# A change to a kernel

A Trainium2 kernel in Tile for eight cores. Each change is traced through the code before it is run; then its result is given, and at the end why.

## The inputs

From the reference program:

~~~python
D_MODEL = 1024
BATCH = 1
SEQ = 1024
DEPTH = 1
FOX_HEADS = 8
FOX_DIM = 64
FOX_W = FOX_HEADS * FOX_DIM
DSA_HEADS = 8
DSA_DIM = 64
DSA_W = DSA_HEADS * DSA_DIM
IDX_HEADS = 8
IDX_DIM = 64
TOPK_MAX = 256
D_FF = 2816
QB = 128
ALPHA = (2.0 * DEPTH) ** 0.25
BETA = (8.0 * DEPTH) ** -0.25
LN_EPS = 1e-5
NEG_INF = -1e30
IDX_SCALE = (IDX_HEADS ** -0.5) * (IDX_DIM ** -0.5)
IN_WIDTHS = (FOX_W, FOX_W, FOX_W, FOX_HEADS,
             DSA_W, DSA_W, DSA_W, IDX_HEADS * IDX_DIM, IDX_DIM, IDX_HEADS,
             D_MODEL, D_MODEL)
IN_SCALES = (1.0, 1.0, BETA, 1.0,
             1.0, 1.0, BETA, 1.0, 1.0, 1.0,
             1.0, 1.0)
N_IN = sum(IN_WIDTHS)
kernel_name = "fox_dsa_gated_hybrid_deepnorm"
_drawn_inputs = setup_float32
def setup_float32(seed: int = 0) -> dict:
    key = jax.random.key(0)
    keys = jax.random.split(key, 32)
    f32 = jnp.float32
    def nrm(k, shape, fan_in, scale=1.0):
        return jax.random.normal(k, shape, f32) * (scale * fan_in ** -0.5)
    x = jax.random.normal(keys[0], (BATCH, SEQ, D_MODEL), f32)
    in_keys = jax.random.split(keys[1], len(IN_WIDTHS))
    w_in = jnp.concatenate(
        [nrm(kk, (DEPTH, D_MODEL, w), D_MODEL, s)
         for kk, w, s in zip(in_keys, IN_WIDTHS, IN_SCALES)], axis=-1)
    b_forget = jax.random.uniform(keys[2], (DEPTH, FOX_HEADS), f32, 1.0, 6.0)
    w_branch_a = nrm(keys[3], (DEPTH, FOX_W, D_MODEL), FOX_W)
    w_branch_b = nrm(keys[4], (DEPTH, DSA_W, D_MODEL), DSA_W)
    w_out = nrm(keys[5], (DEPTH, D_MODEL, D_MODEL), D_MODEL, BETA)
    ln1_g = 1.0 + 0.02 * jax.random.normal(keys[6], (DEPTH, D_MODEL), f32)
    ln1_b = 0.02 * jax.random.normal(keys[7], (DEPTH, D_MODEL), f32)
    w_ffn_in = nrm(keys[8], (DEPTH, D_MODEL, 2 * D_FF), D_MODEL, BETA)
    w_ffn_out = nrm(keys[9], (DEPTH, D_FF, D_MODEL), D_FF, BETA)
    ln2_g = 1.0 + 0.02 * jax.random.normal(keys[10], (DEPTH, D_MODEL), f32)
    ln2_b = 0.02 * jax.random.normal(keys[11], (DEPTH, D_MODEL), f32)
    return {"x": x, "w_in": w_in, "b_forget": b_forget,
            "w_branch_a": w_branch_a, "w_branch_b": w_branch_b, "w_out": w_out,
            "ln1_g": ln1_g, "ln1_b": ln1_b,
            "w_ffn_in": w_ffn_in, "w_ffn_out": w_ffn_out,
            "ln2_g": ln2_g, "ln2_b": ln2_b}
def setup_float32(seed=0):
    import zlib
    import numpy as np
    out = dict(_drawn_inputs(seed))
    spreads = {}
    factors = {'ln1_g': 2.732, 'ln1_b': 2.854, 'ln2_g': 2.926, 'ln2_b': 2.83}
    for name, (base, spread) in spreads.items():
        noise = np.random.default_rng([zlib.crc32(name.encode()), seed]).standard_normal(out[name].shape)
        drawn = base * np.exp(spread * noise) if base else spread * noise
        out[name] = __import__('jax').numpy.asarray(drawn.astype(out[name].dtype))
    for name, factor in factors.items():
        out[name] = (out[name] * factor).astype(out[name].dtype)
    return out
def setup_inputs():
    return {k: jnp.asarray(v).astype(jnp.bfloat16) for k, v in setup_float32(0).items()}
~~~

## The kernel

This version passes the check below.

~~~python
import numpy as np
import ml_dtypes
import concourse.tile as tile
import concourse.bass as bass
from concourse import mybir
BF = mybir.dt.bfloat16
F32 = mybir.dt.float32
ACT = mybir.ActivationFunctionType
ALU = mybir.AluOpType
AX = mybir.AxisListType
NEG = -1e30
BIG = 2.0 ** 64
ALPHA = 2.0 ** 0.25
LN_EPS = 1e-5
NTRI = 9
PV_ORDER = (0, 2, 3, 4, 5, 6, 7, 1)
O_FQ, O_FK, O_FV, O_FL = 0, 512, 1024, 1536
O_DQ, O_DK, O_DV = 1544, 2056, 2568
O_IQ, O_IK, O_IW, O_GA = 3080, 3592, 3656, 3664
def input_shard_spec():
    return {}
def _tables():
    bf = ml_dtypes.bfloat16
    i = np.arange(128)
    ident = np.eye(128, dtype=np.float32)
    tri_q = np.where(i[None, :] > i[:, None], NEG, 0.0)
    tri_k = np.where(i[:, None] > i[None, :], NEG, 0.0)
    ones = np.ones((128, 128))
    cbf = np.concatenate([ident, tri_q, np.full((128, 128), NEG), tri_k, 2048.0 * ident], axis=1).astype(bf)
    pow3 = np.broadcast_to(3.0 ** np.arange(NTRI + 1), (128, NTRI + 1))
    cf = np.concatenate([(i[:, None] <= i[None, :]).astype(np.float32), ones, pow3], axis=1).astype(np.float32)
    k = np.arange(1024)
    p = np.arange(128)
    causal = np.zeros((8, 128, 1024), np.float32)
    alibi = np.zeros((8, 2, 1024), np.float32)
    for c in range(8):
        q = 256 * (3 - p // 32) + 32 * c + p % 32
        causal[c] = np.where(k[None, :] > q[:, None], NEG, 0.0)
        slope = 2.0 ** -(c + 1.0)
        alibi[c, 0] = slope * (8 * (k // 8))
        alibi[c, 1] = slope * (k % 8)
    return cbf, cf, causal.astype(bf), alibi.astype(bf)
def kernel(tc, ins, outs):
    nc = tc.nc
    V, S, T, G = nc.vector, nc.scalar, nc.tensor, nc.gpsimd
    GROUP = [list(range(8))]
    cbf_d, cf_d, causal_d, alibi_d = [
        nc.inline_tensor(a, name=n) for a, n in zip(_tables(), ("cbf", "cf", "causal", "alibi"))
    ]
    x, w_in, out = ins["x"][0], ins["w_in"][0], outs[0][0]
    pid = nc.sync.partition_id()
    with (
        tc.tile_pool(name="big", bufs=1) as big,
        tc.tile_pool(name="misc", bufs=1) as misc,
        tc.tile_pool(name="two", bufs=2) as two,
        tc.tile_pool(name="pb", bufs=2, space=bass.MemoryType.PSUM) as pb,
        tc.tile_pool(name="psm", bufs=4, space=bass.MemoryType.PSUM) as psm,
    ):
        A, B, C = 0, 90112, 135168
        xc = big.tile([128, 1024], BF, name="xc", offset=A)
        xcT = big.tile([128, 8, 128], BF, name="xcT", offset=A + 2048)
        junk = big.tile([128, 512], BF, name="junk", offset=A + 4096)
        wA = big.tile([128, 8, 128], BF, name="wA", offset=A + 16384)
        wB = big.tile([128, 8, 128], BF, name="wB", offset=A + 18432)
        wv = big.tile([128, 8, 129], BF, name="wv", offset=A + 20480)
        w_idx = big.tile([128, 8, 584], BF, name="w_idx", offset=A + 22656)
        wdq = big.tile([128, 8, 512], BF, name="wdq", offset=A + 32000)
        wg = big.tile([128, 8, 2048], BF, name="wg", offset=A + 40192)
        PT = big.tile([128, 8, 1024], BF, name="PT", offset=A + 72960)
        xT = big.tile([128, 8, 8, 128], BF, name="xT", offset=B)
        Kd = big.tile([128, 8, 1024], BF, name="Kd", offset=B + 16384)
        Vd = big.tile([128, 8, 8, 65], BF, name="Vd", offset=B + 32768)
        score = big.tile([128, 1024], F32, name="score", offset=C)
        scr = big.tile([128, 1024], F32, name="scr", offset=C + 4096)
        Ac = big.tile([128, 1024], BF, name="Ac", offset=C + 8192)
        Nb = big.tile([128, 1024], BF, name="Nb", offset=C + 10240)
        cb = big.tile([128, 1024], BF, name="cb", offset=C + 12288)
        diw = big.tile([128, 8, 128], BF, name="diw", offset=C + 14336)
        iqT = big.tile([128, 8, 128], BF, name="iqT", offset=C + 16384)
        ikT = big.tile([128, 8, 128], BF, name="ikT", offset=C + 18432)
        dksrc = big.tile([66, 1024], BF, name="dksrc", offset=C + 20480)
        dvsrc = big.tile([128, 8, 65], BF, name="dvsrc", offset=C + 22528)
        Rs = [big.tile([128, 1024], BF, name=f"R{i}", offset=C + 24576 + 2048 * i) for i in range(2)]
        iks = big.tile([64, 128], BF, name="iks", offset=C + 28672)
        def behind(a, b):
            tc.add_manual_dep(a.ins, b.ins.name, mybir.DependencyInfo(mybir.DependencyClass.NoSync, mybir.DependencyReason.DATA), reason="order")
        def after(a, b):
            tc.add_manual_dep(a.ins, b.ins.name, mybir.DependencyInfo(mybir.DependencyClass.Sync, mybir.DependencyReason.DATA), reason="order")
        cbf = misc.tile([128, 640], BF, name="cbf")
        cf = misc.tile([128, 256 + NTRI + 1], F32, name="cf")
        ident, tri_q, _, tri_k, ident2k = [cbf[:, i * 128:(i + 1) * 128] for i in range(5)]
        neg_tri_k = cbf[:, 256:512]
        triU, ones_f, pow3 = cf[:, 0:128], cf[:, 128:256], cf[:, 256:257 + NTRI]
        xr = misc.tile([128, 1024], BF, name="xr")
        def wsl(lo, n):
            return w_in[:, lo:lo + n].rearrange("(k p) c -> p k c", p=128)
        def whead(lo, n=64):
            return w_in[:, bass.ds(pid * 64 + lo, n)].rearrange("(k p) c -> p k c", p=128)
        S.preload_act_table_set("natural_log_exp_and_others")
        dma = nc.sync.dma_start
        V.memset(junk[:], 0.0)
        def warm(n):
            ps = psm.tile([128, 512], F32, name="jk", tag="s")
            for _ in range(n):
                T.matmul(ps[:], junk[:, 0:128], junk[:], start=True, stop=True)
        warm(9)
        xv = x.rearrange("(j c r) d -> j c r d", j=4, c=8)
        S.dma_start(out=cbf[:], in_=cbf_d[:, :])
        S.dma_start(out=w_idx[:, :, 512:584], in_=w_in[:, O_IK:O_IK + 72].rearrange("(k p) c -> p k c", p=128))
        for g in range(4):
            dma(out=xr[32 * g:32 * g + 32, :], in_=xv[3 - g, bass.ds(pid, 1), :, :].rearrange("o r d -> (o r) d"))
        for c0 in (0, 256):
            dma(out=w_idx[:, :, c0:c0 + 256], in_=w_in[:, O_IQ + c0:O_IQ + c0 + 256].rearrange("(k p) c -> p k c", p=128))
        dma(out=xc[:], in_=x[bass.ds(pid * 128, 128), :])
        G.memset(ikT[64:128], 0.0)
        G.memset(iqT[64:128], 0.0)
        flip = [0]
        def evac(out, in_, scale=None):
            flip[0] ^= 1
            if flip[0]:
                if scale is None:
                    V.tensor_copy(out, in_)
                else:
                    V.tensor_scalar(out, in_, scale, None, ALU.mult)
            else:
                S.activation(out, in_, ACT.Copy, scale=1.0 if scale is None else scale)
        def transpose_rows(dst, src, n, scale=None):
            ps = psm.tile([128, n, 128], BF, name="tp", tag="s")
            for k in range(n):
                T.transpose(ps[:, k, :], src[:, k * 128:(k + 1) * 128], ident)
            evac(dst, ps[:], scale)
        xrT = misc.tile([128, 8, 128], BF, name="xrT")
        for h in range(2):
            transpose_rows(xrT[:, 4 * h:4 * h + 4, :], xr[:, 512 * h:512 * h + 512], 4)
        warm(2)
        ps = psm.tile([72, 128], F32, name="ikp", tag="s")
        for k in range(8):
            T.matmul(ps[:], w_idx[:, k, 512:584], xrT[:, k, :], start=k == 0, stop=k == 7)
        V.tensor_copy(iks[:], ps[0:64, :])
        ps = psm.tile([128, 8], F32, name="iwp", tag="s")
        for k in range(8):
            T.matmul(ps[:], xrT[:, k, :], w_idx[:, k, 576:584], start=k == 0, stop=k == 7)
        iw = misc.tile([128, 8], F32, name="iw")
        V.tensor_copy(iw[:], ps[:])
        for h in range(8):
            dgate = V.tensor_scalar(diw[:, h, :], ident, iw[:, h:h + 1], None, ALU.mult)
        iqv = iqT[0:64].rearrange("p (m two) r -> p m two r", two=2)
        for mh in range(2):
            ps = psm.tile([128, 2, 128], F32, name="iqp", tag="s")
            for m in range(2):
                for k in range(8):
                    c0 = (2 * mh + m) * 128
                    T.matmul(ps[:, m, :], w_idx[:, k, c0:c0 + 128], xrT[:, k, :], start=k == 0, stop=k == 7)
            S.copy(iqv[:, 2 * mh:2 * mh + 2, 1, :], ps[64:128])
            V.tensor_copy(iqv[:, 2 * mh:2 * mh + 2, 0, :], ps[0:64])
        transpose_rows(xcT[:], xc[:], 8)
        with tc.collective(replica_groups=GROUP, shared_outs=[ikT[0:64], xT[:]], sems=2) as cc:
            inc = [cc.remote_dma_broadcast_einops(ikT[0:64], iks[:], remote_sem=cc.sems[0], repeat="R p f -> S p R f")]
            trig = cc.last_trigger
            inc.append(cc.remote_dma_broadcast_einops(xT[:].rearrange("p t k f -> p t (k f)"), xcT[:].rearrange("p k f -> p (k f)"),
                                                  remote_sem=cc.sems[1], repeat="R p f -> S p R f"))
            cc.wait_inc(cc.sems[0], inc[0], acquire=[ikT[0:64]])
            cc.wait_inc(cc.sems[1], inc[1], acquire=[xT[:]])
        def late(ap, v):
            behind(G.memset(ap, v), trig)
        Vf = misc.tile([128, 8, 65], BF, name="Vf")
        late(Vf[:, :, 64:65], 2.0)
        late(dvsrc[:, :, 64:65], 2.0)
        Qf = misc.tile([128, 1024], BF, name="Qf", tag="qf")
        Kf = misc.tile([128, 1024], BF, name="Kf", tag="kf")
        late(Qf[64:128, :], 0.0)
        late(Qf[64:66, :], 1.0)
        late(Kf[64:128, :], 0.0)
        late(Kf[96:97, :], 1.0)
        for t in range(4, 8):
            w = 128 - 32 * (t // 2)
            late(PT[:, t, :].rearrange("p (c q) -> p c q", c=8)[:, :, w:96], 0.0)
        Qd = misc.tile([128, 8, 128], BF, name="Qd")
        late(Qd[64:128, :, :], 0.0)
        late(Qd[64:66, :, :], -1.0 / BIG)
        late(Kd[64:128, :, :], 0.0)
        ikv = ikT[:].rearrange("p c (g r) -> p g c r", g=4)[:, ::-1]
        def idx_scores(h):
            out = []
            for n in range(2):
                ps = psm.tile([128, 512], F32, name="ixp", tag="s")
                out.append((ps, T.matmul(ps[:], iqT[:, h, :], ikv[:, 2 * n:2 * n + 2], start=True, stop=True)))
            return out
        acc = pb.tile([128, 1024], F32, name="acc", tag="b")
        isc = {0: idx_scores(0), 1: idx_scores(1)}
        gate = isc[0][0][1]
        for h in range(8):
            R = Rs[h % 2]
            S.activation(R[:, 0:512], isc[h][0][0][:], ACT.Relu)
            lastR = V.tensor_scalar(R[:, 512:1024], isc[h][1][0][:], 0.0, None, ALU.max)
            for n in range(2):
                lastidx = T.matmul(acc[:, n * 512:(n + 1) * 512], diw[:, h, :], R[:, n * 512:(n + 1) * 512], start=h == 0, stop=h == 7)
            if h + 2 < 8:
                isc[h + 2] = idx_scores(h + 2)
        for o, i in ((wA[:, :, 64:128], whead(O_DK)), (wA[:, :, 0:64], whead(O_FK)), (wv[:, :, 0:64], whead(O_FV)), (wv[:, :, 64:128], whead(O_DV)),
                     (wv[:, :, 128:129], w_in[:, bass.ds(pid + O_FL, 1)].rearrange("(k p) c -> p k c", p=128))):
            after(dma(out=o, in_=i), dgate)
        after(dma(out=cb[:], in_=causal_d[bass.ds(pid, 1), :, :].rearrange("o r d -> (o r) d")), gate)
        after(dma(out=cf[:], in_=cf_d[:, :]), gate)
        after(dma(out=dksrc[64:66, :], in_=alibi_d[bass.ds(pid, 1), :, :].rearrange("o r d -> (o r) d")), gate)
        after(dma(out=wB[:], in_=whead(O_FQ, 128)), gate)
        bfor = misc.tile([128, 1], BF, name="bfor")
        after(dma(out=bfor[:], in_=ins["b_forget"][0:1, bass.ds(pid, 1)].to_broadcast([128, 1])), gate)
        after(dma(out=wdq[:], in_=wsl(O_DQ, 512)), gate)
        for i in range(4):
            wgl = dma(out=wg[:, :, i * 512:(i + 1) * 512], in_=wsl(O_GA + i * 512, 512))
            after(wgl, gate)
        hi0 = misc.tile([128, 1], F32, name="hi0")
        nlo = misc.tile([128, 1], F32, name="nlo")
        V.tensor_tensor_reduce(score[:], acc[:], cb[:], 1.0, -3e38, ALU.add, ALU.max, hi0[:])
        V.tensor_tensor_reduce(scr[:], cb[:], acc[:], 1.0, -3e38, ALU.subtract, ALU.max, nlo[:])
        rng = misc.tile([128, 1], F32, name="rng")
        SC = misc.tile([128, NTRI + 1], F32, name="SC")
        NS = misc.tile([128, NTRI + 1], F32, name="NS")
        cnt = misc.tile([128, NTRI + 1], F32, name="cnt")
        sgn = misc.tile([128, NTRI], F32, name="sgn")
        tb = misc.tile([128, NTRI + 1, 2], F32, name="tb")
        cst = misc.tile([128, NTRI, 2], F32, name="cst")
        hh = misc.tile([128, NTRI, 2], F32, name="hh")
        V.tensor_scalar(nlo[:], nlo[:], 0.0, None, ALU.max)
        V.scalar_tensor_tensor(rng[:], hi0[:], 0.0, nlo[:], ALU.max, ALU.add)
        V.tensor_scalar(rng[:], rng[:], 1.0001, 1e-30, ALU.mult, ALU.add)
        V.reciprocal(rng[:], rng[:])
        V.tensor_scalar(SC[:], pow3, rng[:], None, ALU.mult)
        V.scalar_tensor_tensor(rng[:], nlo[:], -1.0, rng[:], ALU.mult, ALU.mult)
        V.tensor_scalar(tb[:, 0, 0:1], rng[:], 1.0 / 3, None, ALU.add)
        V.tensor_scalar(tb[:, 0, 1:2], rng[:], 2.0 / 3, None, ALU.add)
        V.tensor_scalar(NS[:], SC[:], -1.0, None, ALU.mult)
        cmpv = scr[:].bitcast(BF)[:, 0:1024]
        for n in range(NTRI):
            last = n == NTRI - 1
            S.activation(Ac[:], score[:], ACT.Sign, bias=tb[:, n, 1:2], scale=NS[:, n:n + 1], accum_out=sgn[:, n:n + 1])
            V.scalar_tensor_tensor(cmpv, score[:], SC[:, n:n + 1], tb[:, n, 0:1].to_broadcast([128, 1024]),
                                   ALU.mult, ALU.is_ge, cnt[:, n:n + 1])
            for i, o in enumerate((-1.05, 0.05) if last else (-2.0 / 3, -1.0 / 3)):
                G.tensor_scalar(cst[:, n, i:i + 1], tb[:, n, 0:1], 3.0, o, ALU.mult, ALU.add)
            V.scalar_tensor_tensor(hh[:, n, :], sgn[:, n:n + 1].to_broadcast([128, 2]), 512.5, cst[:, n, :], ALU.is_le, ALU.add)
            V.scalar_tensor_tensor(tb[:, n + 1, :], cnt[:, n:n + 1].to_broadcast([128, 2]), 255.5, hh[:, n, :], ALU.is_ge, ALU.add)
        MB = misc.tile([128, 1024], BF, name="MB")
        V.tensor_scalar(Ac[:], score[:], SC[:, NTRI:NTRI + 1], tb[:, NTRI, 0:1], ALU.mult, ALU.is_lt)
        V.scalar_tensor_tensor(Nb[:], score[:], SC[:, NTRI:NTRI + 1], tb[:, NTRI, 1:2].to_broadcast([128, 1024]),
                               ALU.mult, ALU.is_le, cnt[:, NTRI:NTRI + 1])
        def proj_pair(w):
            ps = pb.tile([128, 1024], F32, name="ps", tag="b")
            for n in range(2):
                for k in range(8):
                    behind(T.matmul(ps[:, n * 512:(n + 1) * 512], w[:, k, :], xT[:, 4 * n:4 * n + 4, k, :], start=k == 0, stop=k == 7), lastidx)
            return ps
        fl = misc.tile([128, 8], F32, name="fl")
        for t0, nt in ((0, 3), (3, 3), (6, 2)):
            ps = psm.tile([128, nt, 129], F32, name="vp", tag="s")
            for t in range(nt):
                for k in range(8):
                    behind(T.matmul(ps[:, t, :], xT[:, t0 + t, k, :], wv[:, k, :], start=k == 0, stop=k == 7), lastidx)
            with tc.high_priority():
                V.tensor_copy(fl[:, t0:t0 + nt].unsqueeze(2), ps[:, :, 128:129])
                S.copy(dvsrc[:, t0:t0 + nt, 0:64], ps[:, :, 64:128])
                V.tensor_copy(Vf[:, t0:t0 + nt, 0:64], ps[:, :, 0:64])
        psk = proj_pair(wA)
        S.copy(dksrc[0:64, :], psk[64:128, :])
        with tc.collective(replica_groups=GROUP, shared_outs=[Kd[0:66], Vd[:]], sems=1) as cc:
            (recv,) = cc.sems
            inc = cc.remote_dma_broadcast_einops(Kd[0:66], dksrc[:], remote_sem=recv, repeat="R p f -> S p R f")
            inc += cc.remote_dma_broadcast_einops(
                Vd[:].rearrange("p h t d -> p h (t d)"), dvsrc[:].rearrange("p t d -> p (t d)"),
                remote_sem=recv, repeat="R p f -> S p R f")
            cc.wait_inc(recv, inc, acquire=[Kd[0:66], Vd[:]])
        ps = proj_pair(wB)
        S.activation(Qf[0:64, :], ps[0:64, :], ACT.Copy, scale=0.125)
        with tc.high_priority():
            e = misc.tile([128, 8], F32, name="e")
            r = misc.tile([128, 8], F32, name="r")
            L = misc.tile([128, 8], F32, name="L")
            Lp = misc.tile([128, 2, 8], F32, name="Lp")
            bff = misc.tile([128, 2], F32, name="bff")
            G.tensor_copy(bff[:, 0:1], bfor[:])
            G.tensor_scalar(bff[:, 1:2], bfor[:], -1.0, None, ALU.mult)
            S.activation(e[:], fl[:], ACT.Abs, bias=bff[:, 0:1])
            S.activation(r[:], fl[:], ACT.Relu, bias=bff[:, 1:2], scale=-1.0)
            S.activation(e[:], e[:], ACT.Exp, scale=-1.0)
            lnop = S.activation(e[:], e[:], ACT.Ln, bias=1.0)
            G.tensor_tensor(L[:], r[:], e[:], ALU.add)
            G.memset(Lp[:, 0, 0:1], 0.0)
            G.tensor_copy(Lp[:, 0, 1:8], L[:, 0:7])
            for i, d in enumerate((1, 2, 4)):
                a, b = Lp[:, i % 2], Lp[:, (i + 1) % 2]
                G.tensor_copy(b[:, 0:d], a[:, 0:d])
                G.tensor_tensor(b[:, d:8], a[:, d:8], a[:, 0:8 - d], ALU.add)
            ps = psm.tile([128, 8], F32, name="cps", tag="s")
            T.matmul(ps[:], triU, L[:], start=True, stop=False)
            T.matmul(ps[:], ones_f, Lp[:, 1], start=False, stop=True)
            negc = misc.tile([128, 8], F32, name="negc")
            S.copy(negc[:], ps[:])
            chl = misc.tile([128, 8, 2], BF, name="chl")
            G.tensor_copy(chl[:, :, 0], negc[:])
            G.tensor_tensor(negc[:], negc[:], chl[:, :, 0], ALU.subtract)
            G.tensor_copy(chl[:, :, 1], negc[:])
            G.tensor_tensor(negc[:], negc[:], chl[:, :, 1], ALU.subtract)
            for t in range(8):
                T.matmul(psk[64:66, t * 128:(t + 1) * 128], chl[:, t, :], ident, start=True, stop=True, tile_position=(0, 64))
            S.copy(Kf[0:66, :], psk[0:66, :])
        ps = psm.tile([128, 4, 128], F32, name="dqp", tag="s")
        for m in range(4):
            for k in range(8):
                T.matmul(ps[:, m, :], wdq[:, k, m * 128:(m + 1) * 128], xrT[:, k, :], start=k == 0, stop=k == 7)
        qdv = Qd[0:64].rearrange("p (m two) r -> p m two r", two=2)
        S.activation(qdv[:, :, 0, :], ps[0:64], ACT.Copy, scale=-0.125 / BIG)
        S.activation(qdv[:, :, 1, :], ps[64:128], ACT.Copy, scale=-0.125 / BIG)
        tg = [misc.tile([128, 8, 128], BF, name=f"tg{i}") for i in range(2)]
        nm = misc.tile([128, 8], BF, name="nm")
        def gate_part(q):
            br, mh = q // 2, q % 2
            ps = psm.tile([128, 4, 128], F32, name="gp", tag="s")
            for m in range(4):
                c0 = br * 1024 + mh * 512 + m * 128
                for k in range(8):
                    T.matmul(ps[:, m, :], wg[:, k, c0:c0 + 128], xrT[:, k, :], start=k == 0, stop=k == 7)
            after(S.activation(tg[br][:, 4 * mh:4 * mh + 4, :], ps[:], ACT.Tanh, scale=0.5), lnop)
        def fox_max(i):
            n = (i + 1) * 128
            ps = pb.tile([128, 1024], F32, name="ps", tag="b") if n > 512 else psm.tile([128, 512], F32, name="ps5", tag="s")
            for lo in range(0, n, 512):
                hi = min(n, lo + 512)
                T.matmul(ps[:, lo:hi], Qf[:, i * 128:n], Kf[:, lo:hi], start=True, stop=hi < n)
            T.matmul(ps[:, n - 128:n], ident, tri_q, start=False, stop=True)
            V.reduce_max(nm[:, i:i + 1], ps[:, 0:n], axis=AX.X, negate=True)
        for i in range(8):
            fox_max(i)
            if 2 <= i < 6:
                gate_part(i - 2)
        ps = pb.tile([128, 1024], F32, name="ps", tag="b")
        for i in range(8):
            T.matmul(ps[96:97, i * 128:(i + 1) * 128], nm[:, i:i + 1], ident, start=True, stop=True, tile_position=(0, 96))
        S.copy(Qf[96:97, :], ps[96:97, :])
        V.tensor_tensor_scan(scr[:], Ac[:], Nb[:], cnt[:, NTRI:NTRI + 1], ALU.add, ALU.subtract)
        lev = pb.tile([128, 1024], F32, name="lev", tag="b")
        for n in range(2):
            sl = slice(n * 512, (n + 1) * 512)
            T.matmul(lev[:, sl], ident2k, Ac[:, sl], start=True, stop=False)
            T.matmul(lev[:, sl], ident2k, Nb[:, sl], start=False, stop=True)
        tk = V.scalar_tensor_tensor(MB[:], scr[:], 1280.5, lev[:], ALU.add, ALU.is_le)
        def dsa_scores(h):
            ps = pb.tile([128, 1024], F32, name="ps", tag="b")
            for n in range(2):
                T.matmul(ps[:, n * 512:(n + 1) * 512], Qd[:, h, :], Kd[:, h, n * 512:(n + 1) * 512], start=True, stop=True)
            return ps
        def fox_probs(t):
            q0 = 256 * (t // 2)
            if t < 4:
                ps, b0 = pb.tile([128, 1024], F32, name="ps", tag="b"), 0
            else:
                ps, b0 = psm.tile([128, 512], F32, name="ps5", tag="s"), 512
            for lo, hi in ((q0, 512), (max(512, q0), 1024)):
                if lo >= hi:
                    continue
                diag = lo <= t * 128 < hi
                T.matmul(ps[:, lo - b0:hi - b0], Kf[:, t * 128:(t + 1) * 128], Qf[:, lo:hi], start=True, stop=not diag)
                if diag and t % 2:
                    T.matmul(ps[:, q0 - b0:q0 - b0 + 256], ident, neg_tri_k, start=False, stop=True)
                elif diag:
                    T.matmul(ps[:, q0 - b0:q0 - b0 + 128], ident, tri_k, start=False, stop=True)
            nj = 4 - t // 2
            S.activation(PT[:, t].rearrange("p (c g r) -> p g c r", c=8, g=4)[:, 0:nj][:, ::-1],
                         ps[:, q0 - b0:1024 - b0].rearrange("p (j c r) -> p j c r", j=nj, c=8), ACT.Exp, bias=negc[:, t:t + 1])
        sps = {}
        for t in range(8):
            fox_probs(t)
            if t == 3:
                sps[0] = dsa_scores(0)
        oasrc = misc.tile([128, 8, 64], BF, name="oasrc")
        oarcv = misc.tile([128, 8, 64], BF, name="oarcv")
        ra = misc.tile([128, 8], F32, name="ra")
        def normalize(dst, ps, r, b):
            pv = ps[:].rearrange("p (c d) -> p c d", d=65)
            V.reciprocal(r[:, 4 * b:4 * b + 4], pv[:, :, 64])
            V.tensor_tensor(dst[:, 4 * b:4 * b + 4, :], pv[:, :, 0:64],
                            r[:, 4 * b:4 * b + 4].unsqueeze(2).to_broadcast([128, 4, 64]), ALU.mult)
        def fox_out():
            for b in range(2):
                ps = psm.tile([128, 260], F32, name="fpv", tag="s")
                for c in range(4 * b, 4 * b + 4):
                    o0 = (c % 4) * 65
                    for t in PV_ORDER:
                        w = 128 if t < 2 else 96
                        T.matmul(ps[0:w, o0:o0 + 65], PT[:, t, c * 128:c * 128 + w], Vf[:, t, :], start=t == 0, stop=t == 1)
                normalize(oasrc, ps, ra, b)
            with tc.collective(replica_groups=GROUP, shared_outs=[oarcv[:]], sems=1) as cc:
                (recv,) = cc.sems
                inc = cc.remote_dma_broadcast_einops(oarcv[:], oasrc[:], remote_sem=recv, rearrange="R P S F -> S P R F")
                cc.wait_inc(recv, inc, acquire=[oarcv[:]])
        wa = big.tile([128, 4, 1024], BF, name="wa", offset=C)
        wb = big.tile([128, 4, 1024], BF, name="wb", offset=C + 8192)
        wo = big.tile([128, 8, 1024], BF, name="wo", offset=C + 16384)
        lnr = [misc.tile([128, 1024], BF, name=f"lnr{i}", tag=t) for i, t in enumerate(("qf", "kf", "l2", "l3"))]
        win = [big.tile([128, 8, 2, 512 if i < 5 else 256], BF, name=f"win{i}", offset=A + 16384 * i) for i in range(6)]
        prev = [wgl, wgl]
        def chain(out, in_):
            d = dma(out=out, in_=in_)
            after(d, prev[-2])
            prev.append(d)
        def load_win(i):
            w = 512 if i < 5 else 256
            for half in range(2):
                c0 = half * 2816 + i * 512
                chain(win[i][:, :, half, :], ins["w_ffn_in"][0][:, c0:c0 + w].rearrange("(k p) c -> p k c", p=128))
        load_win(0)
        chain(wo[:, 0:4, :], ins["w_out"][0, 0:512].rearrange("(k p) c -> p k c", p=128))
        chain(wo[:, 4:8, :], ins["w_out"][0, 512:1024].rearrange("(k p) c -> p k c", p=128))
        load_win(1)
        chain(wa[:], ins["w_branch_a"][0].rearrange("(k p) c -> p k c", p=128))
        chain(wb[:], ins["w_branch_b"][0].rearrange("(k p) c -> p k c", p=128))
        load_win(2)
        load_win(3)
        for i, n in enumerate(("ln1_g", "ln1_b", "ln2_g", "ln2_b")):
            chain(lnr[i][:], ins[n][0:1, :].to_broadcast([128, 1024]))
        load_win(4)
        load_win(5)
        oaT = misc.tile([128, 4, 128], BF, name="oaT")
        obT = misc.tile([128, 4, 128], BF, name="obT")
        mg = [big.tile([128, 4, 128], F32, name=f"mg{i}", offset=B + 12288 + 2048 * i) for i in range(2)]
        mt = [big.tile([128, 4, 128], F32, name=f"mt{i}", offset=B + 8192 + 2048 * i) for i in range(2)]
        def branch(oT, w, n):
            ps = psm.tile([128, 4, 128], F32, name="bp", tag="s")
            for m in range(4):
                for k in range(4):
                    c0 = n * 512 + m * 128
                    T.matmul(ps[:, m, :], w[:, k, c0:c0 + 128], oT[:, k, :], start=k == 0, stop=k == 3)
            return ps
        mx = misc.tile([128, 8], F32, name="mx")
        Ps = [misc.tile([128, 1024], BF, name=f"P{i}") for i in range(2)]
        Phs = [big.tile([128, 832], BF, name=f"Ph{i}", offset=B + 4096 + 1664 * i) for i in range(2)]
        pso = [None, None]
        ob = misc.tile([128, 8, 64], BF, name="ob")
        rb = misc.tile([128, 8], F32, name="rb")
        scds = [big.tile([128, 1024], F32, name="scd0", offset=B + 8192), big.tile([128, 1024], F32, name="scd1", offset=B)]
        def dsa_pv(h):
            Ph, o0 = Phs[h % 2], (h % 4) * 65
            if h % 4 == 0:
                pso[h // 4] = psm.tile([128, 260], F32, name="pso", tag="s")
            po = pso[h // 4]
            for t in PV_ORDER:
                w = 128 if t < 2 else 96
                o = 128 * t if t < 2 else 96 * t + 64
                T.matmul(po[0:w, o0:o0 + 65], Ph[:, o:o + w], Vd[:, h, t, :], start=t == 0, stop=t == 1)
        def dsa_norm(b):
            normalize(ob, pso[b], rb, b)
        def dsa_tr(b):
            transpose_rows(obT[:, 2 * b:2 * b + 2, :], ob[:, 4 * b:4 * b + 4, :].rearrange("p h d -> p (h d)"), 2)
        sps[1] = dsa_scores(1)
        for h in range(8):
            scd, P, Ph = scds[h % 2], Ps[h % 2], Phs[h % 2]
            V.tensor_tensor_reduce(scd[:], sps[h][:], MB[:], BIG, 3e38, ALU.add, ALU.min, mx[:, h:h + 1])
            lastexp = S.activation(P[:], scd[:], ACT.Exp, bias=mx[:, h:h + 1], scale=-1.0)
            if h + 2 < 8:
                sps[h + 2] = dsa_scores(h + 2)
            for half in range(2):
                ps = psm.tile([128, 512], BF, name="ptp", tag="s")
                for t in range(4 * half, 4 * half + 4):
                    w = 128 if t < 2 else 96
                    o = (128 * t if t < 2 else 96 * t + 64) - 448 * half
                    T.transpose(ps[:, o:o + w], P[0:w, t * 128:(t + 1) * 128], ident[0:w, 0:w])
                if half == 0:
                    V.tensor_copy(Ph[:, 0:448], ps[:, 0:448])
                else:
                    S.copy(Ph[:, 448:832], ps[:, 0:384])
            if h == 0:
                fox_out()
            if h:
                dsa_pv(h - 1)
            if h == 5:
                dsa_norm(0)
                transpose_rows(oaT[:], oarcv[:].rearrange("p h d -> p (h d)"), 4)
            if h >= 6:
                n = h - 6
                ps = branch(oaT, wa, n)
                V.scalar_tensor_tensor(mg[n][:], tg[0][:, 4 * n:4 * n + 4, :], 1.0, ps[:], ALU.add, ALU.mult)
        dsa_pv(7)
        after(S.preload_act_table_set("silu_and_others"), lastexp)
        dsa_tr(0)
        dsa_norm(1)
        dsa_tr(1)
        mT = misc.tile([128, 8, 128], BF, name="mT", tag="mo")
        for n in range(2):
            ps = branch(obT, wb, n)
            V.scalar_tensor_tensor(mt[n][:], tg[1][:, 4 * n:4 * n + 4, :], 1.0, ps[:], ALU.add, ALU.mult)
            V.tensor_add(mT[:, 4 * n:4 * n + 4, :], mg[n][:], mt[n][:])
        def layer_stats(zt, tagn):
            st = misc.tile([128, 2, 6], F32, name=f"st{tagn}")
            mv = misc.tile([128, 2], F32, name=f"mv{tagn}")
            rs = misc.tile([128, 1], F32, name=f"rs{tagn}")
            for n in range(2):
                V.bn_stats(st[:, n, :], zt[:, n * 512:(n + 1) * 512])
            V.bn_aggr(mv[:], st[:].rearrange("p a b -> p (a b)"))
            V.tensor_scalar(rs[:], mv[:, 1:2], LN_EPS, None, ALU.add)
            G.tensor_tensor(rs[:], rs[:], mhalf[:], ALU.pow)
            return mv, rs
        mhalf = misc.tile([128, 1], F32, name="mhalf")
        G.memset(mhalf[:], -0.5)
        g1c = misc.tile([128, 8], F32, name="g1c")
        b1c = misc.tile([128, 8], F32, name="b1c")
        lnb = misc.tile([128, 2, 8], BF, name="lnb")
        with nc.allow_non_contiguous_dma("layer norm vectors"):
            after(G.dma_start(out=lnb[:, 0, :], in_=ins["ln1_g"][0].rearrange("(k p) -> p k", p=128)), gate)
            after(G.dma_start(out=lnb[:, 1, :], in_=ins["ln1_b"][0].rearrange("(k p) -> p k", p=128)), gate)
        behind(V.tensor_copy(g1c[:], lnb[:, 0, :]), tk)
        behind(V.tensor_copy(b1c[:], lnb[:, 1, :]), tk)
        z1 = big.tile([128, 1024], F32, name="z1", offset=C + 12288)
        pso2 = [psm.tile([128, 512], F32, name="wop", tag="s") for _ in range(2)]
        for kh in range(2):
            for n in range(2):
                sl = slice(n * 512, (n + 1) * 512)
                for k in range(4 * kh, 4 * kh + 4):
                    T.matmul(pso2[n][:], mT[:, k, :], wo[:, k, sl], start=k == 0, stop=k == 7)
        for n in range(2):
            sl = slice(n * 512, (n + 1) * 512)
            V.scalar_tensor_tensor(z1[:, sl], xr[:, sl], ALPHA, pso2[n][:], ALU.mult, ALU.add)
        mv, rs = layer_stats(z1, "1")
        y1 = misc.tile([128, 1024], BF, name="y1", tag="my")
        V.tensor_scalar(y1[:], z1[:], mv[:, 0:1], rs[:], ALU.subtract, ALU.mult)
        x1T = big.tile([128, 8, 128], BF, name="x1T", offset=C)
        x1a = big.tile([128, 1024], F32, name="x1a", offset=C + 2048)
        hT = big.tile([128, 22, 128], BF, name="hT", offset=C + 6144)
        every = [big.tile([128, 8, 512], BF, name=f"every{i}", offset=C + 12288 + 8192 * i) for i in range(2)]
        for half in range(2):
            ps = psm.tile([128, 4, 128], BF, name="tp", tag="s")
            for k in range(4 * half, 4 * half + 4):
                T.transpose(ps[:, k - 4 * half, :], y1[:, k * 128:(k + 1) * 128], ident)
            for k in range(4 * half, 4 * half + 4):
                if half:
                    S.activation(x1T[:, k, :], ps[:, k - 4, :], ACT.Identity, bias=b1c[:, k:k + 1], scale=g1c[:, k:k + 1])
                else:
                    x1e = V.tensor_scalar(x1T[:, k, :], ps[:, k, :], g1c[:, k:k + 1], b1c[:, k:k + 1], ALU.mult, ALU.add)
        wf2 = big.tile([128, 22, 1024], BF, name="wf2", offset=B)
        for k0, k1 in ((8, 12), (12, 17), (17, 22), (0, 4), (4, 8)):
            chain(wf2[:, k0:k1, :], ins["w_ffn_out"][0, 128 * k0:128 * k1, :].rearrange("(k p) c -> p k c", p=128))
        psy = [psm.tile([128, 512], F32, name="psy", tag="s") for _ in range(2)]
        for i in range(6):
            w = 512 if i < 5 else 256
            m = w // 128
            ps = pb.tile([128, 2, 4, 128], F32, name="ps", tag="b")
            for half in range(2):
                for j in range(m):
                    for k in range(8):
                        T.matmul(ps[:, half, j, :], win[i][:, k, half, j * 128:(j + 1) * 128], x1T[:, k, :], start=k == 0, stop=k == 7)
            sg = two.tile([128, 4, 128], BF, name="sg")
            S.activation(sg[:, 0:m], ps[:, 0, 0:m], ACT.Silu)
            V.tensor_tensor(hT[:, 4 * i:4 * i + m, :], sg[:, 0:m], ps[:, 1, 0:m], ALU.mult)
        for n in range(2):
            sl = slice(n * 512, (n + 1) * 512)
            for k in (*range(8, 22), *range(8)):
                T.matmul(psy[n][:], hT[:, k, :], wf2[:, k, sl], start=k == 8, stop=k == 7)
        behind(V.tensor_tensor(x1a[:], y1[:], lnr[0][:], ALU.mult), x1e)
        V.tensor_tensor(x1a[:], x1a[:], lnr[1][:], ALU.add)
        z2 = x1a
        for n in range(2):
            sl = slice(n * 512, (n + 1) * 512)
            V.scalar_tensor_tensor(z2[:, sl], x1a[:, sl], ALPHA, psy[n][:], ALU.mult, ALU.add)
        mv, rs = layer_stats(z2, "2")
        yo = misc.tile([128, 1024], BF, name="yo", tag="mo")
        ov = out.rearrange("(j c r) d -> j r c d", j=4, c=8)
        for n in range(2):
            sl = slice(n * 512, (n + 1) * 512)
            V.scalar_tensor_tensor(z2[:, sl], z2[:, sl], mv[:, 0:1], lnr[2][:, sl], ALU.subtract, ALU.mult)
            V.scalar_tensor_tensor(yo[:, sl], z2[:, sl], rs[:], lnr[3][:, sl], ALU.mult, ALU.add)
        with tc.collective(replica_groups=GROUP, shared_outs=[e[:] for e in every], sems=2) as cc:
            incs = [cc.remote_dma_broadcast_einops(every[n][:], yo[:, n * 512:(n + 1) * 512], remote_sem=cc.sems[n], repeat="R p f -> S p R f") for n in range(2)]
            for n in range(2):
                cc.wait_inc(cc.sems[n], incs[n], acquire=[every[n][:]])
        for n in range(2):
            for g in range(4):
                (nc.sync if g % 2 else nc.scalar).dma_start(out=ov[3 - g, :, :, n * 512:(n + 1) * 512], in_=every[n][32 * g:32 * g + 32])
~~~

## The check

Each version is built for the chip and then run in the instruction-level simulator with its race detector on. The run must end, and the outputs must be finite and agree with the reference within bounds. A version can fail by a data race, a semaphore race, a deadlock, NaN or inf, wrong values, a read of memory that it has not written, or a refusal by the build. The simulator fills memory that was never written with NaN and refuses most reads of bytes that still belong to an earlier tile. Tile gives a tile its slot at its first write; tiles of one tag take their slots in the order in which the code first writes them, while other ready work may be reordered; a deadlock over slots is found when the kernel is built. The race detector takes semaphore waits and drains, with what follows from them, as order. Queue order serves between TensorE's matmuls and transposes, except in the row-tile case below; on another engine it does not order a compute instruction's write after an earlier compute instruction's read, whatever the distance. It also counts as data races, when nothing orders them, two engines on one PSUM bank and 32-partition quadrant, reads included; two matmuls from different row tiles of one tiling mode into one bank and quadrant; and two Pool instructions in which different Q7 cores both read or both write the same 16 partitions, the cores being counted from each operand's start partition. A wait on an engine's compute instruction covers its earlier compute instructions. Most reads of SBUF or PSUM bytes last written under another tensor's name are refused, padding included.

## Change 1, to the kernel above

~~~diff
--- before.py
+++ after.py
@@ -136,7 +136,7 @@
         ps = psm.tile([72, 128], F32, name="ikp", tag="s")
         for k in range(8):
             T.matmul(ps[:], w_idx[:, k, 512:584], xrT[:, k, :], start=k == 0, stop=k == 7)
-        V.tensor_copy(iks[:], ps[0:64, :])
+        cbgate = V.tensor_copy(iks[:], ps[0:64, :])
         ps = psm.tile([128, 8], F32, name="iwp", tag="s")
         for k in range(8):
             T.matmul(ps[:], xrT[:, k, :], w_idx[:, k, 576:584], start=k == 0, stop=k == 7)
@@ -164,8 +164,8 @@
         def late(ap, v):
             behind(G.memset(ap, v), trig)
         Vf = misc.tile([128, 8, 65], BF, name="Vf")
-        late(Vf[:, :, 64:65], 2.0)
-        late(dvsrc[:, :, 64:65], 2.0)
+        late(Vf[:, :, 64:65], 1.0)
+        late(dvsrc[:, :, 64:65], 1.0)
         Qf = misc.tile([128, 1024], BF, name="Qf", tag="qf")
         Kf = misc.tile([128, 1024], BF, name="Kf", tag="kf")
         late(Qf[64:128, :], 0.0)
@@ -197,11 +197,12 @@
                 lastidx = T.matmul(acc[:, n * 512:(n + 1) * 512], diw[:, h, :], R[:, n * 512:(n + 1) * 512], start=h == 0, stop=h == 7)
             if h + 2 < 8:
                 isc[h + 2] = idx_scores(h + 2)
-        for o, i in ((wA[:, :, 64:128], whead(O_DK)), (wA[:, :, 0:64], whead(O_FK)), (wv[:, :, 0:64], whead(O_FV)), (wv[:, :, 64:128], whead(O_DV)),
-                     (wv[:, :, 128:129], w_in[:, bass.ds(pid + O_FL, 1)].rearrange("(k p) c -> p k c", p=128))):
+        after(dma(out=cb[:], in_=causal_d[bass.ds(pid, 1), :, :].rearrange("o r d -> (o r) d")), cbgate)
+        for o, i in ((wv[:, :, 0:64], whead(O_FV)), (wv[:, :, 64:128], whead(O_DV)),
+                     (wv[:, :, 128:129], w_in[:, bass.ds(pid + O_FL, 1)].rearrange("(k p) c -> p k c", p=128)), (cf[:], cf_d[:, :])):
             after(dma(out=o, in_=i), dgate)
-        after(dma(out=cb[:], in_=causal_d[bass.ds(pid, 1), :, :].rearrange("o r d -> (o r) d")), gate)
-        after(dma(out=cf[:], in_=cf_d[:, :]), gate)
+        after(dma(out=wA[:, :, 64:128], in_=whead(O_DK)), gate)
+        after(dma(out=wA[:, :, 0:64], in_=whead(O_FK)), gate)
         after(dma(out=dksrc[64:66, :], in_=alibi_d[bass.ds(pid, 1), :, :].rearrange("o r d -> (o r) d")), gate)
         after(dma(out=wB[:], in_=whead(O_FQ, 128)), gate)
         bfor = misc.tile([128, 1], BF, name="bfor")
@@ -262,7 +263,8 @@
                 S.copy(dvsrc[:, t0:t0 + nt, 0:64], ps[:, :, 64:128])
                 V.tensor_copy(Vf[:, t0:t0 + nt, 0:64], ps[:, :, 0:64])
         psk = proj_pair(wA)
-        S.copy(dksrc[0:64, :], psk[64:128, :])
+        for n in range(2):
+            S.copy(dksrc[0:64, n * 512:n * 512 + 512], psk[64:128, n * 512:n * 512 + 512])
         with tc.collective(replica_groups=GROUP, shared_outs=[Kd[0:66], Vd[:]], sems=1) as cc:
             (recv,) = cc.sems
             inc = cc.remote_dma_broadcast_einops(Kd[0:66], dksrc[:], remote_sem=recv, repeat="R p f -> S p R f")
@@ -303,7 +305,8 @@
             G.tensor_tensor(negc[:], negc[:], chl[:, :, 1], ALU.subtract)
             for t in range(8):
                 T.matmul(psk[64:66, t * 128:(t + 1) * 128], chl[:, t, :], ident, start=True, stop=True, tile_position=(0, 64))
-            S.copy(Kf[0:66, :], psk[0:66, :])
+            for n in range(2):
+                S.copy(Kf[0:66, n * 512:n * 512 + 512], psk[0:66, n * 512:n * 512 + 512])
         ps = psm.tile([128, 4, 128], F32, name="dqp", tag="s")
         for m in range(4):
             for k in range(8):
@@ -313,6 +316,10 @@
         S.activation(qdv[:, :, 1, :], ps[64:128], ACT.Copy, scale=-0.125 / BIG)
         tg = [misc.tile([128, 8, 128], BF, name=f"tg{i}") for i in range(2)]
         nm = misc.tile([128, 8], BF, name="nm")
+        nm2 = misc.tile([128, 8, 2], F32, name="nm2")
+        mone = misc.tile([128, 1], F32, name="mone")
+        late(mone[:], -1.0)
+        late(nm2[:], 3e38)
         def gate_part(q):
             br, mh = q // 2, q % 2
             ps = psm.tile([128, 4, 128], F32, name="gp", tag="s")
@@ -320,7 +327,11 @@
                 c0 = br * 1024 + mh * 512 + m * 128
                 for k in range(8):
                     T.matmul(ps[:, m, :], wg[:, k, c0:c0 + 128], xrT[:, k, :], start=k == 0, stop=k == 7)
-            after(S.activation(tg[br][:, 4 * mh:4 * mh + 4, :], ps[:], ACT.Tanh, scale=0.5), lnop)
+            e = big.tile([128, 4, 128], F32, name=f"sge{q}", offset=C + 12288 + 2048 * (q % 2))
+            S.activation(e[:], ps[:], ACT.Exp, scale=-1.0)
+            G.tensor_scalar(e[:], e[:], 1.0, None, ALU.add)
+            G.tensor_tensor(tg[br][:, 4 * mh:4 * mh + 4, :].rearrange("p m r -> p (m r)"), e[:].rearrange("p m r -> p (m r)"),
+                            mone[:].to_broadcast([128, 512]), ALU.pow)
         def fox_max(i):
             n = (i + 1) * 128
             ps = pb.tile([128, 1024], F32, name="ps", tag="b") if n > 512 else psm.tile([128, 512], F32, name="ps5", tag="s")
@@ -328,15 +339,16 @@
                 hi = min(n, lo + 512)
                 T.matmul(ps[:, lo:hi], Qf[:, i * 128:n], Kf[:, lo:hi], start=True, stop=hi < n)
             T.matmul(ps[:, n - 128:n], ident, tri_q, start=False, stop=True)
-            V.reduce_max(nm[:, i:i + 1], ps[:, 0:n], axis=AX.X, negate=True)
+            for lo in range(0, n, 512):
+                V.reduce_max(nm2[:, i, lo // 512:lo // 512 + 1], ps[:, lo:min(n, lo + 512)], axis=AX.X, negate=True)
         for i in range(8):
             fox_max(i)
-            if 2 <= i < 6:
-                gate_part(i - 2)
+        V.tensor_tensor(nm[:], nm2[:, :, 0], nm2[:, :, 1], ALU.min)
         ps = pb.tile([128, 1024], F32, name="ps", tag="b")
         for i in range(8):
             T.matmul(ps[96:97, i * 128:(i + 1) * 128], nm[:, i:i + 1], ident, start=True, stop=True, tile_position=(0, 96))
-        S.copy(Qf[96:97, :], ps[96:97, :])
+        for n in range(2):
+            S.copy(Qf[96:97, n * 512:n * 512 + 512], ps[96:97, n * 512:n * 512 + 512])
         V.tensor_tensor_scan(scr[:], Ac[:], Nb[:], cnt[:, NTRI:NTRI + 1], ALU.add, ALU.subtract)
         lev = pb.tile([128, 1024], F32, name="lev", tag="b")
         for n in range(2):
@@ -370,8 +382,8 @@
         sps = {}
         for t in range(8):
             fox_probs(t)
-            if t == 3:
-                sps[0] = dsa_scores(0)
+        sps[0] = dsa_scores(0)
+        sps[1] = dsa_scores(1)
         oasrc = misc.tile([128, 8, 64], BF, name="oasrc")
         oarcv = misc.tile([128, 8, 64], BF, name="oarcv")
         ra = misc.tile([128, 8], F32, name="ra")
@@ -451,7 +463,9 @@
             normalize(ob, pso[b], rb, b)
         def dsa_tr(b):
             transpose_rows(obT[:, 2 * b:2 * b + 2, :], ob[:, 4 * b:4 * b + 4, :].rearrange("p h d -> p (h d)"), 2)
-        sps[1] = dsa_scores(1)
+        fox_out()
+        for q in range(4):
+            gate_part(q)
         for h in range(8):
             scd, P, Ph = scds[h % 2], Ps[h % 2], Phs[h % 2]
             V.tensor_tensor_reduce(scd[:], sps[h][:], MB[:], BIG, 3e38, ALU.add, ALU.min, mx[:, h:h + 1])
@@ -468,8 +482,6 @@
                     V.tensor_copy(Ph[:, 0:448], ps[:, 0:448])
                 else:
                     S.copy(Ph[:, 448:832], ps[:, 0:384])
-            if h == 0:
-                fox_out()
             if h:
                 dsa_pv(h - 1)
             if h == 5:
@@ -478,7 +490,7 @@
             if h >= 6:
                 n = h - 6
                 ps = branch(oaT, wa, n)
-                V.scalar_tensor_tensor(mg[n][:], tg[0][:, 4 * n:4 * n + 4, :], 1.0, ps[:], ALU.add, ALU.mult)
+                V.tensor_tensor(mg[n][:], tg[0][:, 4 * n:4 * n + 4, :], ps[:], ALU.mult)
         dsa_pv(7)
         after(S.preload_act_table_set("silu_and_others"), lastexp)
         dsa_tr(0)
@@ -487,7 +499,7 @@
         mT = misc.tile([128, 8, 128], BF, name="mT", tag="mo")
         for n in range(2):
             ps = branch(obT, wb, n)
-            V.scalar_tensor_tensor(mt[n][:], tg[1][:, 4 * n:4 * n + 4, :], 1.0, ps[:], ALU.add, ALU.mult)
+            V.tensor_tensor(mt[n][:], tg[1][:, 4 * n:4 * n + 4, :], ps[:], ALU.mult)
             V.tensor_add(mT[:, 4 * n:4 * n + 4, :], mg[n][:], mt[n][:])
         def layer_stats(zt, tagn):
             st = misc.tile([128, 2, 6], F32, name=f"st{tagn}")
~~~

### Trace

1. Hunks in order.
 - `cbgate` names the copy into `iks`.
 - The ones columns of `Vf` and `dvsrc` go from 2.0 to 1.0.
 - The loads of `cb`, `wv`, `cf` and `wA` get a new order, and those of `cb`, `cf` and `wA` new gates.
 - The copies from `psk` to `dksrc` and to `Kf`, and the copy into `Qf[96:97]`, split into 512-column halves.
 - `nm2` [128,8,2] F32 and `mone` [128,1] F32 are new in `misc`.
 - `gate_part` becomes Exp, add 1, pow -1, through new tiles `sge{q}` in `big` at C+12288+2048*(q%2).
 - `fox_max` reduces per 512 columns.
 - The four `gate_part` calls move from the `fox_max` loop to just before the DSA loop. `dsa_scores(0)` and `dsa_scores(1)` follow `fox_probs`, and `fox_out()` precedes the gates.
 - `mg` and `mt` become plain products.

2. Do the moved loads still precede their readers? `cb` is read by the two `V.tensor_tensor_reduce` lines, `cf` first by `V.tensor_scalar(SC[:], pow3, ...)`, and `wA` by `proj_pair(wA)`. All three reads stand below the DMA lines in the code. The waits named in `after` are `iks`, the last `diw` write and the first index matmul, all traced earlier, and none needs these loads. Tile tracks the tile dependency from write to read, so this hunk closes.

3. Does the arithmetic of the gate agree? Before, tanh(x/2)+1 equals 2σ(x), and the denominator column 2.0 halved the branch. Now `tg` is (exp(-x)+1)^-1 = σ(x), and the column is 1.0 for both `Vf` and `dvsrc`, hence for the `Vd` that is received. `mg` and `mt` multiply without the +1. Both branches keep their value. x is a projection of unit scale, so exp(-x) stays finite in F32.

4. Split maxima. For i=0, n=128: one pass, `nm2[:,0,0:1]`, while slot 1 holds 3e38 from `late(nm2[:], 3e38)`. For i=3, n=512: one pass. For i=4, n=640: `lo`=0 and 512, the second over 128 columns. For i=7, two passes of 512. `ALU.min` of two negated maxima is the negated overall maximum, and 3e38 never wins. The memset precedes the reductions in code and touches the same tile, so it is ordered. The two inputs of the min are in SBUF and both start at partition 0, so the quadrant rule for VectorE does not bite.

5. Operands of the new Pool work. `e` and `mone` are SBUF, and `tg` is SBUF bf16. The Trainium skill's PSUM page bars GpSimd from PSUM, but the only PSUM reader here is `S.activation(e[:], ps[:], ACT.Exp, scale=-1.0)` on ScalarE. All operands start at partition 0, so each Q7 core stays on its own 16 partitions. Exp is in the set preloaded as `natural_log_exp_and_others`. The local name `e` hides the outer `e` inside the function only.

6. The half copies. `psk` halves are columns 0:512 and 512:1024, one bank each. `dksrc[0:64]` is fully covered before the broadcast, with rows 64:66 from the alibi load. `Kf[0:66]` and `Qf[96:97]` are fully covered too. Closed by the `n * 512` ranges.

7. Which bytes do the `sge` tiles share? Each is 4*128*4 = 2048 bytes. q=0 and q=2 take C+12288 to C+14336; q=1 and q=3 take C+14336 to C+16384. In the early life of the region these are `cb` and `diw`, both finished before the gates. But `wb = big.tile([128, 4, 1024], BF, name="wb", offset=C + 8192)` spans C+8192 to C+16384. `wb[:, 2, :]` is exactly the first range and `wb[:, 3, :]` the second.

8. Are the lives of `wb` and `sge` disjoint in code order? `chain(wb[:], ...)` stands after `load_win(1)` and `chain(wa[:], ...)`, above the DSA helpers. The moved `for q in range(4): gate_part(q)` stands below it. The reader, `ps = branch(obT, wb, n)`, stands after the DSA loop. So in code order `wb` is written, then the `sge` tiles are written over half of it, then `wb` is read. In the old code the gates came before and used no such tile.

9. What follows if `wb` gets its place first? Its release depends on its last reader, the matmuls in `branch(obT, wb, n)`. `sge0` is first written by the Exp, which must hold until those bytes are released. The `gp` tile in tag "s" is held until that Exp reads it. Tag "s" has four slots: `gp` for q=0, 1, 2, 3 take all four, and none is read. The next "s" tile is `ptp` for h=0, which feeds `Ph`, then `dsa_pv`, `ob`, `obT`, and so the reader of `wb`. The chain is Exp → release of `wb` → `branch(obT, wb)` → `obT` → `ptp` → slot of `gp` → Exp. It is closed.

10. Can the schedule avoid it by placing the `sge` tiles first? `wb` waits on `after(d, prev[-2])`, that is the second half of `win1`, and on the release of `Ac`, `Nb`, `cb` and `diw`. None of these needs a gate: `Ac` and `Nb` end with the scan and the `lev` matmuls, and `wa` before it on the queue ends with `tk`. The gates' first write of "s" comes after the two `fpv` tiles, which need all eight `fox_probs` exponentials. So `wb` has the earlier place in the code and no dependency on the gates. Only if the long weight chain runs late could all four `sge` tiles come and go first. If `wb` slips between `sge0` and `sge2`, the cycle returns for `sge2`. The printed lines hold no edge that sends `wb` behind the gates.

11. Other waits that the move adds. `load_win(2)` covers A+32768 to A+49152 and waits for `wg`, now read later. Its readers are in the feed-forward part, and the gates do not need them, so this only delays. `dsa_scores(0)` and `dsa_scores(1)` take both "b" slots after `fox_probs` is done with them; `fox_out` and the gates use "s" only. The removed `lnop` wait ordered table use and carries no data.

12. Weighing. Values, operands, reductions and gates hold. The one fault found is the place of `sge` over `wb[:, 2:4]`, with `wb` loaded before and read after in code order. With `wb` placed first, slots and release form a cycle that the build finds. A schedule that lets the weight chain lag past all the gates would escape it and would probably pass. The forecast is a deadlock, with that doubt about the order of placement.

Verdict before the run: it deadlocks (chance of passing: 29 in 100).

### Result

The version deadlocked.

~~~text
concourse.bass_interp.DeadlockException: Deadlock detected!
Tile sge0_899 (needed by I-900, InstActivation from kernel.py::331) is waiting for a slot of tag 'offset=147456 bytes=2048 bufs=1 align_bytes=32' of pool 'big' (bufs=1); live tiles on the bytes of that tag's free slots: wb_745.
Tile sge1_936 (needed by I-937, InstActivation from kernel.py::331) is waiting for a slot of tag 'offset=149504 bytes=2048 bufs=1 align_bytes=32' of pool 'big' (bufs=1); live tiles on the bytes of that tag's free slots: wb_745.
Tile ptp_1019 (needed by I-1020, InstMatmult from kernel.py::480) is waiting for a slot of tag 's' of pool 'psm' (bufs=4); all of that tag's slots are held by gp_866, gp_903, gp_940, gp_977.
Tile ps_1109 (needed by I-1110, InstMatmult from kernel.py::362) is waiting for a slot of tag 'b' of pool 'pb' (bufs=2); all of that tag's slots are held by ps_1059, ps_1084.
If the tiles on a line above must be live at the same time, raise bufs= for their tag or give some of them another tag.
If tiles on the same bytes must be live at the same time, give one of them other bytes, for example with offset= or a larger ring window.
Core 0, ins I-901, InstTensorScalarPtr from kernel.py::332 deadlocked waiting for instruction I-900, InstActivation from kernel.py::331 to complete in instruction I-901
Core 0, ins I-902, InstTensorTensor from kernel.py::333 deadlocked waiting for instruction I-901, InstTensorScalarPtr from kernel.py::332 to complete in instruction I-902
Core 0, ins I-938, InstTensorScalarPtr from kernel.py::332 deadlocked waiting for instruction I-937, InstActivation from kernel.py::331 to complete in instruction I-938
Core 0, ins I-939, InstTensorTensor from kernel.py::333 deadlocked waiting for instruction I-938, InstTensorScalarPtr from kernel.py::332 to complete in instruction I-939
Core 0, ins I-974, InstActivation from kernel.py::331 deadlocked waiting for instruction I-900, InstActivation from kernel.py::331 to start in instruction I-974
[cut]
~~~

## Trying a fix

Steps 7 to 9 found this: `sge0_899` and `sge1_936` wait at 147456 and 149504 for `wb_745`, while `gp_866` to `gp_977` hold all "s" slots against `ptp_1019`. The repair needs bytes with no tile between `xT` and the gates: those `mg` takes later, at `B + 12288`.

~~~diff
--- before.py
+++ after.py
@@ -328,5 +328,5 @@
                 for k in range(8):
                     T.matmul(ps[:, m, :], wg[:, k, c0:c0 + 128], xrT[:, k, :], start=k == 0, stop=k == 7)
-            e = big.tile([128, 4, 128], F32, name=f"sge{q}", offset=C + 12288 + 2048 * (q % 2))
+            e = big.tile([128, 4, 128], F32, name=f"sge{q}", offset=B + 12288 + 2048 * (q % 2))
             S.activation(e[:], ps[:], ACT.Exp, scale=-1.0)
             G.tensor_scalar(e[:], e[:], 1.0, None, ALU.add)
~~~

`xT` covers B to B+16384 and ends with the value and `wA`/`wB` projections, ahead of the gates. `scd0` ends at B+12288, `Kd` starts at B+16384, and `mg` is first written at h=6, so each `sge` waits only on finished work. `mg[0]` and `mg[1]` now also wait for gates 2 and 3, which need nothing from the DSA loop. The remaining risk is a value or race fault hidden by the early stop, in the Pool powers or the split copies. Chance of passing: 85 in 100.

The patched version passed the check.

The run confirms that the move by one base, from C to B, ends the deadlock, and it shows no race or wrong value; the patched version was not run on a chip. It cures the fault and keeps the change. It ties `mg[0]` and `mg[1]` to the powers of gates 2 and 3. "each `sge` waits only on finished work" is false: `sge2` and `sge3` wait for the powers that read `sge0` and `sge1`. Chaining `wb` below the gate loop is another place.

## Why change 1 failed

The rule is that of tiles placed by offset that overlap, Tile keeps the first writes in program order, each waiting for the last use of the tiles written earlier on its bytes. It is settled from the tools' source, and the message shows such a wait. The starting kernel's gates wrote `Tanh` straight into `tg`, with no scratch tile on `wb`'s bytes.

On a chip. The build stops while the instructions are being ordered, so no program exists and nothing reaches a chip.

The trace in hindsight. The forecast was right. Step 9 decided it, with the bytes found in step 7 and the code order in step 8. Step 10 left open whether `wb` or the `sge` tiles would be placed first; the failing run found `wb` live, and Tile's program order for first writes on shared bytes settles it, so the lagging schedule that steps 10 and 12 imagined does not arise. Step 11's "ordered table use" for the removed `lnop` wait is a guess that no printed line or message tests; the patched version passed without that wait. One sentence of step 10 is too broad, the one on `wb` slipping between `sge0` and `sge2`: if `sge0` and `sge1` were both done before `wb` was placed, only two `gp` tiles would stay unread, and by recount the two "s" slots left would be enough for the matmuls of both `branch(obT, wb, n)` calls to run and release `wb`.

To carry over. When a change adds a scratch tile at a fixed offset, or moves its writer, list every tile on those bytes and check in code order that none is written before the scratch tile and read after it. If one is, check whether that late read depends on the scratch tile's work or on slots held by tiles that its writer has yet to read.
